# A change to a kernel

A Trainium2 kernel in raw Bass. Each change is traced through the code before it is run; then its result is given, and at the end why.

## The inputs

From the reference program:

~~~python
D_MODEL = 1024
BATCH = 1
SEQ = 256
DEPTH = 2
MLA_HEADS = 8
MLA_NOPE = 64
MLA_ROPE = 32
MLA_V = 64
MLA_QK = MLA_NOPE + MLA_ROPE
MLA_Q_RANK = 256
MLA_KV_RANK = 128
ROPE_THETA = 10000.0
Q_BLOCK = 128
MOBA_HEADS = 8
MOBA_HEAD_DIM = 64
MOBA_W = MOBA_HEADS * MOBA_HEAD_DIM
MOBA_BLOCK = 256
MOBA_TOPK = 3
MOBA_Q_CHUNK = 16
S5_GROUP = 16
S5_GROUPS = D_MODEL // S5_GROUP
S5_STATE = 64
S5_CHUNK = 128
DT_MIN = 1e-3
DT_MAX = 1e-1
D_FF = 4 * D_MODEL
EPS = 1e-6
N_EVEN = (DEPTH + 1) // 2
N_ODD = DEPTH // 2
IN_SIZES = [MLA_Q_RANK, MLA_KV_RANK, MLA_ROPE, MOBA_W, MOBA_W, MOBA_W]
IN_COLS = sum(IN_SIZES)
IN_SPLITS = [int(v) for v in np.cumsum(IN_SIZES)[:-1]]
MIX_WIDTH = MLA_HEADS * MLA_V + MOBA_W
DEPTH_2 = 1
D_MIX = D_MODEL
CONV_CH = D_MIX // 2
CONV_GROUPS = 8
CONV_K = 3
N_HEADS = 8
N_KV_HEADS = 2
HEAD_DIM = 64
ATTN_WIDTH = N_HEADS * HEAD_DIM
KV_WIDTH = N_KV_HEADS * HEAD_DIM
IN_WIDTH = 3 * CONV_CH + ATTN_WIDTH + 2 * KV_WIDTH
WINDOW = 128
BLOCK = 128
def setup_inputs(seed=0):
    out = dict(first_inputs(seed))
    for name, value in second_inputs(seed + 1).items():
        if name != "x":
            out[name + "_2"] = value
    return out
def setup_inputs(seed=0):
    import zlib
    import numpy as np
    out = dict(_drawn_inputs(seed))
    spreads = {}
    factors = {'mix_norm_g': 5.642,
     'g_cq': 8.0,
     'g_ckv': 8.0,
     'g_qn_mla': 8.0,
     'g_kn_mla': 8.0,
     'g_qn_moba': 8.0,
     'g_kn_moba': 8.0,
     'lam_re': 64.0,
     'lam_im': 30.368,
     'log_dt': 34.544,
     'b_re': 40.392,
     'b_im': 41.152,
     'c_re': 42.0,
     'c_im': 40.736,
     'b_ada_2': 3.953,
     'norm1_g_2': 2.674,
     'q_norm_g_2': 8.0,
     'k_norm_g_2': 8.0,
     'sinks_2': 200.0,
     'rel_bias_2': 11.591,
     'conv_out_g_2': 102.439,
     'attn_out_g_2': 100.492,
     'norm2_g_2': 30.16,
     'ffn_norm_g': 4.872,
     'peer_wq_2': 3.788,
     'peer_keys_2': 3.868,
     'peer_u_2': 4.853,
     'peer_v_2': 3.876}
    for name, (base, spread) in spreads.items():
        noise = np.random.default_rng([zlib.crc32(name.encode()), seed]).standard_normal(out[name].shape)
        drawn = base * np.exp(spread * noise) if base else spread * noise
        out[name] = jnp.asarray(drawn.astype(out[name].dtype))
    for name, factor in factors.items():
        out[name] = (out[name] * factor).astype(out[name].dtype)
    return out
~~~

## The kernel

This version passes the check below. Parts that the changes do not touch are left out, as marked.

~~~python
import math
from contextlib import ExitStack
import concourse.bass as bass
from concourse import mybir
import numpy as np
ALU = mybir.AluOpType
ACT = mybir.ActivationFunctionType
AX = mybir.AxisListType
F32 = mybir.dt.float32
F32R = mybir.dt.float32r
U32 = mybir.dt.uint32
I32 = mybir.dt.int32
NEG = -1.0e30
EPS = 1e-6
UNIT = 1024
NRAW = 4
NDEEP = 8
# ... lines 18 to 27 stand in the diff
OFF_GB = OFF_XR + 2048
OFF_HN = OFF_GB + 2048
OFF_SM = OFF_HN + 2048
def small_layout():
    cols = [("ident", 128), ("mixg", 16), ("lre", 32), ("lim", 32), ("ldt", 32), ("cmask", 128), ("iota", 128), ("bones", 128), ("ones", 1), ("eps", 1),
            ("cos", 32), ("sin", 32), ("iota16", 16), ("starts", 16), ("i32", 32),
            ("ffng", 16), ("n1g", 8), ("n2g", 8), ("gcq", 2), ("gckv", 1),
            ("gqmla", 1), ("gkmla", 1), ("gqmoba", 1), ("gkmoba", 1), ("qng", 1), ("kng", 1),
            ("bada", 32), ("bgate", 8), ("convw", 12), ("convg", 4), ("attng", 4),
            ("sinks", 8)]
    at, out = 0, {}
    for name, n in cols:
        out[name] = (at, n)
        at += n
    return out, at
SML, SMN = small_layout()
SM_FIRST = 240
OFF_ST = OFF_SM + SMN
NST = 480
# ... lines 47 to 81 left out
def weave(main, side):
    for _ in main:
        next(side, None)
def abreast(*gens):
    gens = list(gens)
    while gens:
        for g in list(gens):
            try:
                next(g)
            except StopIteration:
                gens.remove(g)
        yield
def run(steps):
    for _ in steps:
        pass
def build(nc, T, out):
    with ExitStack() as ctx:
        build_in(ctx, nc, T, out)
def build_in(ctx, nc, T, out):
    ar = ctx.enter_context(nc.sbuf_tensor("arena", [128, WORDS], F32))
    act_hl = ctx.enter_context(nc.sbuf_tensor("act_hi_lo", [128, 4096], F32R))
    hth, htl = act_hl[:, 0:2048], act_hl[:, 2048:4096]
    wh = ctx.enter_context(nc.sbuf_tensor("w_hi", [128, NHL * CUT], F32R))
    wl = ctx.enter_context(nc.sbuf_tensor("w_lo", [128, NHL * CUT], F32R))
    ps = [ctx.enter_context(nc.psum_tensor(f"ps{i}", [128, 512], F32)) for i in range(8)]
    signals = []
    def sem(name):
        return ctx.enter_context(nc.semaphore(name))
    def signal(name, kind=Signal):
        signals.append(kind(sem(name)))
        return signals[-1]
    ring_in = [sem(f"ring_in{i}") for i in range(NRAW)]
    deep_in = [sem(f"deep_in{i}") for i in range(NDEEP - NRAW)]
    x_in = [sem(f"x_in{t}") for t in range(2)]
    small_in, rest_in, rank_in, gate_bias_in = sem("small_in"), sem("rest_in"), sem("rank_in"), sem("gate_bias_in")
    parts_in = sem("parts_in")
    ssm_in, win_in, out_done = sem("ssm_in"), sem("window_bias_in"), sem("out_done")
    gather_in = [sem(f"gather_in{i}") for i in range(4)]
    ada_in = [sem(f"ada_in{i}") for i in range(4)]
    cond_in, keys_in = sem("cond_in"), sem("keys_in")
    w_used = signal("weights_used")
    turned = signal("turned")
    mm_done = signal("matmul_done")
    u_done = signal("up_units_done")
# ... lines 126 to 155 left out
    gated = signal("gated")
# ... lines 157 to 161 left out
    def V(off, *dims, p0=0, p1=128):
        n = 1
        for d in dims:
            n *= d
        ap = ar[p0:p1, off:off + n]
        if len(dims) == 2:
            ap = ap.rearrange("p (a b) -> p a b", a=dims[0])
        elif len(dims) == 3:
            ap = ap.rearrange("p (a b c) -> p a b c", a=dims[0], b=dims[1])
        return ap
    def sm(name, p1=128):
        o, n = SML[name]
        return ar[0:p1, OFF_SM + o:OFF_SM + o + n]
# ... lines 175 to 194 left out
    for j, n in enumerate((512, 512, 512, 416)):
        plan += [(f"w_in{j}", T[f"w_in{j}"][u], 2 * n, 2) for u in range(4)]
    plan += [("w_o", T["w_o"][u], UNIT, 2) for u in range(8)]
    for layer in range(2):
        plan += [(f"ff1_{layer}", T["w_ff1"][layer, u], UNIT, 2) for u in range(32)]
        plan += [(f"ff2_{layer}", T["w_ff2"][layer, u], UNIT, 2) for u in range(32)]
        if layer == 0:
            plan += [("w_glu", T["w_glu"][u], UNIT, 2) for u in range(16)]
    plan += [("w_qkv", T["w_qkv0"][u], UNIT, 2) for u in range(4)]
    plan += [("w_qkv", T["w_qkv1"][u], 512, 2) for u in range(4)]
    plan += [("w_conv", T["w_conv"][u], UNIT, 2) for u in range(12)]
    plan += [("w_out", T["w_out"][u], UNIT, 2) for u in (0, 2, 3, 4, 6, 1, 7, 5)]
    plan += [("peer_wq", T["peer_wq"][u], UNIT, 2) for u in range(16)]
    plan += [("peer_u", T["peer_u"][u], UNIT, 0) for u in range(128)]
    plan += [("peer_v", T["peer_v"][u], UNIT, 2) for u in range(128)]
    chunks = [(i, c) for i, x in enumerate(plan) for c in range(x[3])]
    end = {}
    for n, (i, _) in enumerate(chunks):
        end[plan[i][0]] = n + 1
    last_cut = {i: n for n, (i, _) in enumerate(chunks)}
# ... lines 215 to 221 stand in the diff
        if m < 0:
            return OFF_RING + (i % NRAW) * UNIT, ring_in[i % NRAW], i // NRAW + 1, i - NRAW
        if k < 3:
            return DEEP[k], deep_in[k], turn + 1, i - NDEEP if turn else None
        if k == 7:
            return DEEP[3], deep_in[3], turn + 1, i - NDEEP if turn else first_v - 1
        r = (first_v + k - 3) % NRAW
        loaded = (first_v - 1 - r) // NRAW + 1
        return OFF_RING + r * UNIT, ring_in[r], loaded + turn + 1, i - NDEEP if turn else first_v - NRAW + k - 3
    def raw(i):
        o = raw_place(i)[0]
        return ar[:, o:o + plan[i][2]]
    def raw_in(i):
        _, landed, count, _ = raw_place(i)
        return landed, 16 * count
    def raw_piece(n):
        i, c = chunks[n]
        w = plan[i][2] // plan[i][3]
        return raw(i)[:, c * w:(c + 1) * w]
    def cut_places(n):
        i, _ = chunks[n]
        w = plan[i][2] // plan[i][3]
        o = (n % NHL) * CUT
        return wh[:, o:o + w], wl[:, o:o + w]
    POOL_LOWS = (2, 5)
    ident = sm("ident")
    xr = V(OFF_XR, 2, 1024)
    hn = V(OFF_HN, 2, 1024)
# ... lines 250 to 259 left out
    def scale_at(s):
        return V(OFF_HN + 1536 if s == 2 else OFF_SCR, 2, 128)
    def turned_x(s, k):
        return pb(X_BANK[s][k // 2], 2, 2, 128)[:, k % 2]
    def x_gain(s):
        return sm("mixg")[:, 0:8] if s == 0 else sm("ffng")[:, 4 * (s - 1):4 * (s - 1) + 8]
# ... lines 266 to 345 left out
    def att_steps(att, *stages):
        for step in range(att.n + N_STAGES - 1):
            for k, f in sorted(stages, key=lambda x: -x[0]):
                if 0 <= step - k < att.n:
                    f(step - k)
# ... lines 351 to 359 left out
    gb = V(OFF_GB, 1, 1024)
# ... lines 361 to 371 left out
    def ada_due(step):
        return min(N_ADA, 50 * (step + 1) // 64)
# ... lines 374 to 379 left out
    Er, Ei = V(SROT, 32, 64), V(OFF_GB, 32, 64)
# ... lines 381 to 383 left out
    masked_b = V(OFF_HN, 32, 2, 32)
# ... lines 385 to 398 left out
    ident4 = sm("ident").rearrange("p (c j) -> p j c", j=4)
    def s5_turned(b):
        return [V(2048 + 512 * k, 8, 64) for k in range(4)]
    def s5_states(b):
        return [V(SIN + 2048 * b + 512 * k, 8, 64) for k in range(2)]
    def s5_backed(b):
        return [V(4096 + 2048 * (b % 2) + 512 * k, 8, 64) for k in range(4)]
    def s5_bent(b):
        return V(OFF_HN + 512 * b, 8, 64)
    def s5_turns(b):
        n = OFF_GB - SROT
        o = SROT - 20480 + 512 * b
        return V(20480, 2, n)[:, :, o:o + 512]
    X = V(0, 128, DV)
    hT5 = V(20480, 8, 256)
    QP, SCO = 28672, 24576
    hU = V(SCO, 8, DU)
    N_GROUPS = len(GROUPS)
    DOWN = [g for g in range(N_GROUPS) if GROUPS[g][0] >= DV]
    SHARED = [g for g in range(N_GROUPS) if GROUPS[g][0] < DV]
    DOWN = [g for g in DOWN if GROUPS[g][1] == 32] + [g for g in DOWN if GROUPS[g][1] < 32]
    SMALL = [g for g in range(N_GROUPS) if GROUPS[g][1] < 32]
    H_AT = [SCO + 3072, SCO + 2048, 22528, 23552, OFF_GB + 1024][:N_GROUPS][::-1]
    row_h = [V(o, 1024) for o in H_AT]
    row_acc, row_out = row_h, V(0, 8, 256)
    ROW_FIRST = [sum(n for _, n in GROUPS[:g]) for g in range(N_GROUPS + 1)]
    N_ROWS = ROW_FIRST[N_GROUPS]
# ... lines 426 to 432 stand in the diff
    part_pick = {g: V(9728 + 128 * i, 128) for i, g in enumerate(SMALL)}
    part_bank = {g: (7, 5, 4)[i] for i, g in enumerate(SMALL)}
    H_ORDER = [g for g in range(N_GROUPS) if GROUPS[g][1] == 32] + SMALL
    N_H = 2 * N_GROUPS
    N_H_FIRST = 6
# ... lines 438 to 444 stand in the diff
    def last_pass(kind, g):
        return nth[kind, ROW_FIRST[g + 1] - 1]
    def shared_group(s):
        return next(g for g in SHARED if GROUPS[g][0] <= 4 * s < GROUPS[g][0] + GROUPS[g][1])
    SUMS_AT = {g: sum(GROUPS[f][1] for f in DOWN if GROUPS[f][0] < GROUPS[g][0]) for g in DOWN}
    ROW_SUMS = {}
    for g in DOWN[:-1]:
        ROW_SUMS[min(62, 4 + 64 * (last_pass("v", g) + 1 - N_LATE) // (N_PASS - N_LATE)), 0] = g
    row_bank = (6, 7, 2, 3, 4, 5, 6, 7, 2, 3)
    def row_slot(g):
        return V(QP + 1024 * (g % 4), 1024)
    def pass_step(n):
        return 1 + 250 * (n - N_LATE) // (N_PASS - N_LATE)
    qp = V(QP, 16, 256)
    scs = V(SCO, 2, 16, 128)
    keys = V(18432, 16, 128)
    def score_bank(t, b):
        return 2 + (2 * b + 1 - t) % 4
    SEL, SEL2 = 13312, 10240
# ... lines 464 to 470 left out
    STEP, PX, PY = V(OFF_HN + 1024, 8, 16), V(OFF_HN + 1152, 128), V(OFF_HN + 1280, 128)
    RIA = [V(SEL2 + 512 + 128 * m, 128) for m in range(3)]
    SUM = V(SEL2 + 896, 8)
    TMP = [V(OFF_HN + 256 * m, 256) for m in range(2)]
    PICK_ROWS, PICK_EXP, PICK_END = 12, {1: 19, 0: 55}, {1: 24, 0: 56}
    iaT, ibT, gT = V(OFF_GB, 256), V(OFF_GB + 256, 256), V(OFF_GB + 512, 256)
    nib, ng = V(OFF_GB + 768, 64, 2), V(OFF_GB + 896, 64, 2)
    iota = sm("iota")
    ONES_AT = (OFF_HN, OFF_HN + 1024, OFF_GB + 1024)
    def one_hots(s):
        o = ONES_AT[s % len(ONES_AT)]
# ... lines 482 to 488 left out
    def spread_steps():
        n_left, s, emptied, known, late, due, queue = 4 * (64 - N_EARLY // 2), 0, 0, N_EARLY // 2, None, [], []
        n_spread = DV // 4
        i, row = 0, N_BETWEEN
        scatter = {GROUPS[g][0] // 4: g for g in SHARED}
        for j in range(N_EARLY // 2, 64):
            for n in range(4):
                yield "units", j, n
                if s < n_spread and (i + 1) * n_spread >= (s + 1) * (n_left - 12):
                    if len(due) == 2:
                        yield "spread", due[0]
# ... lines 500 to 508 left out
                elif s == n_spread and due:
                    yield "spread", due[0]
# ... lines 511 to 515 left out
                    yield "late", late, min(4 * emptied, DU)
                    known += 1
                    late = None
                if n == 3:
                    late = j
                if j == 63 and n == 1:
                    yield "cut",
                if (row - N_BETWEEN) * (n_left - 12) < (i - 3) * (N_LATE - N_BETWEEN) and row < N_LATE:
                    yield "row", row
                    row += 1
                i += 1
                if j == 63 and n == 2:
                    yield "first",
        assert row == N_LATE and emptied == n_spread
        yield "late", late, DU
    def sync_program(e):
        e.dma_start(V(OFF_SM, SM_FIRST), T["small"][:, 0:SM_FIRST]).then_inc(small_in, 16)
        e.wait_ge(x_in[0], 16)
        for i, (_, source, _, _) in enumerate(plan):
# ... lines 535 to 543 stand in the diff
                e.wait_ge(lo_cut.sem, last_cut[before] + 1)
            e.dma_start(raw(i), source).then_inc(landed, 16)
            if i == 2:
                e.dma_start(V(OFF_SM + SM_FIRST, SMN - SM_FIRST), T["small"][:, SM_FIRST:SMN]).then_inc(rest_in, 16)
            elif i == 5:
                e.dma_start(V(RANK, 2, 768), T["w_uq"].rearrange("k p n -> p k n")).then_inc(rank_in, 16)
                e.dma_start(V(RANK + 1536, 1024), T["w_ukv"]).then_inc(rank_in, 16)
    def tensor_program(e):
        at = dict(n=0)
        def mm(o, l, r, start, stop):
            return e.matmul(o, l, r, start=start, stop=stop)
        def three(o, l, r, start, stop):
            mm(o, l[0], r[0], start, False)
            mm(o, l[0], r[1], False, False)
            return mm(o, l[1], r[0], False, stop)
        def keep_busy(n, bk, what):
            for _ in range(n):
                e.transpose(pb(bk, 4, 128)[:, 0, :], what, what)
        def chunk(name):
# ... lines 563 to 771 left out
        def mix_out(name, ready, banks, side=iter(())):
# ... lines 773 to 778 left out
        def down_last(name, j, side):
# ... lines 780 to 782 left out
            def piece(i):
                while len(pieces) <= i:
# ... lines 785 to 802 left out
        def down(name, units, layer, ada=None, side=iter(())):
            for j in range(units // 2):
                if j == units // 2 - 1:
                    down_last(name, j, side)
                    continue
                hi, lo = HQ[j % 4]
                for m in range(2):
                    for hf in range(2):
                        h, l = chunk(name)
                        if m == 0 and hf == 0:
                            e.wait_ge(*alo_cut[name, j])
                        for t in range(2):
                            if j == 0 and m == 0:
                                bank[2 + 2 * t + hf].take(e, name)
                            at_t = slice(t * 128, (t + 1) * 128)
                            ins = three(pb(2 + 2 * t + hf, 512), (hi[:, m, at_t], lo[:, m, at_t]), (h, l),
                                        j == 0 and m == 0, False)
                        ins.then_inc(*w_used())
                        next(side, None)
                    if ada is not None:
                        ada(m)
        ada_at = dict(n=0)
        def ada_step(m):
            step = ada_at["n"]
            ada_at["n"] += 1
            if step in GATE_SPREAD:
                g = GATE_SPREAD[step]
# ... lines 830 to 835 left out
        def ffn(layer, side=iter(()), between=None):
# ... lines 837 to 849 left out
            down(f"ff2_{layer}", 32, layer, ada_step if layer == 1 else None, side)
# ... lines 851 to 988 left out
        def group_rms(c, at_row):
            s2 = V(at_row, 2, 256)
            bk = GROUP_BANK[c]
            ones = sm("bones").rearrange("p (g n) -> p g n", g=2)[:, :, 0]
# ... lines 993 to 1022 left out
        def pick():
            for t in (1, 0):
# ... lines 1025 to 1035 left out
                if t == 1:
                    e.wait_ge(parts_in, 16)
# ... lines 1038 to 1063 left out
        def rows_of(ns):
            for n in ns:
                g, bk, half = H_ORDER[n // 2], row_bank[n], n % 2
                first, tokens = GROUPS[g]
# ... lines 1068 to 1080 left out
        def scatter(g):
            first, n = GROUPS[g]
# ... lines 1083 to 1085 left out
        def row_sum(g, k):
            n, o = GROUPS[g][1], 2 * DV + SUMS_AT[g]
            if k == 0:
                e.wait_ge(*rows_v["pass", last_pass("v", g)])
# ... lines 1090 to 1093 left out
        def down_T(name):
            for j in range(63):
                hi, both_parts = HQ[j % 4][0], HQB[:, j % 4]
                for m in range(2):
# ... lines 1098 to 1100 left out
                    for hf in range(2):
# ... lines 1102 to 1104 left out
                        for b in ((0, 2, 3, 1) if first else range(4)):
# ... lines 1106 to 1108 left out
                            mm(pb(k, 2, DV), h[:, cols], both_parts[:, m, :, 0:DV], first, False)
                            ins = mm(pb(k, 2, DV)[:, 0, :], l[:, cols], hi[:, m, 0:DV], False, False)
                        ins.then_inc(*w_used())
            down_T_last(name)
        def down_T_last(name):
# ... lines 1114 to 1116 left out
            def piece(i):
                while len(pieces) <= i:
                    pieces.append(chunk(name))
                return pieces[i]
            for hf in range(2):
                for b in range(4):
                    k, cols = 4 * hf + b, slice(128 * b, 128 * b + 128)
                    for m in range(2):
                        h, l = piece(2 * m + hf)
                        mm(pb(k, 2, DV)[:, 0, :], l[:, cols], hi[:, m, 0:DV], False, False)
                        ins = mm(pb(k, 2, DV), h[:, cols], both_parts[:, m, :, 0:DV], False, m == 1)
                        if m == 0:
                            row_sum(DOWN[-1], k)
                    ins.then_inc(*mm_done("down bank", k))
        def back_to_tokens():
            for hf in range(2):
                for t in range(2):
                    bk = 4 * hf + t
                    for k in range(4 * hf, 4 * hf + 4):
                        e.wait_ge(*bank[k]["peer_v"])
# ... lines 1137 to 1152 left out
        side = rank_norms()
# ... lines 1154 to 1156 left out
        side = mla_prep()
# ... lines 1158 to 1185 left out
        side = abreast(window(), groups(gens))
# ... lines 1187 to 1199 left out
        side = pick()
        for j in range(N_EARLY // 2):
# ... lines 1202 to 1208 left out
        for what, *a in spread_steps():
# ... lines 1210 to 1216 left out
            elif what == "spread":
# ... lines 1218 to 1224 left out
                bank[bk].take(e, "spread", s)
                for k in range(4):
                    ins = mm(pb(bk, 4, 128)[:, k, :], oa[:, k, :], ob[:, k, :], True, True)
                ins.then_inc(*mm_done("spread", s))
        down_T("peer_v")
        back_to_tokens()
        assert at["n"] == len(chunks)
    def vector_program(e):
# ... lines 1233 to 1242 left out
        def cut_ahead():
            while at["cut"] <= min(at["n"] + AHEAD, at["last"]):
# ... lines 1245 to 1322 left out
        cosv = sm("cos").rearrange("p (t a d) -> p t a d", t=2, a=1)
        sinv = sm("sin").rearrange("p (t a d) -> p t a d", t=2, a=1)
# ... lines 1325 to 1341 left out
        def heads_sum(n, d, sq_at, event):
            r = stat(f"heads {event}", n)
            e.wait_ge(*squared["heads", event])
            e.tensor_reduce(r, V(sq_at, n, d), AX.X, ALU.add).then_inc(*stats("heads_sum", event))
# ... lines 1346 to 1391 left out
        def attention(name, att):
            def mask(u):
# ... lines 1394 to 1397 left out
                if c["bias"] is None:
                    e.tensor_reduce(nm, sp, AX.X, ALU.max, negate=True).then_inc(*masked(name, u))
# ... lines 1400 to 1435 left out
        def add_to_x(bk, t, j, event, gate=None):
# ... lines 1437 to 1440 left out
            tmp = V(OFF_HN + 1024 * t, 512)
# ... lines 1442 to 1471 left out
        def ada_step(m):
            step = ada_at["n"]
            ada_at["n"] += 1
            if step in GATE_WIDE:
                g = GATE_WIDE[step]
# ... lines 1477 to 1479 left out
            if step in GATE_ADDED:
                g = GATE_ADDED[step]
# ... lines 1482 to 1486 left out
            for n in range(ada_due(step - 1), ada_due(step)):
                ada_load(n)
        def ada_end():
            e.wait_ge(*ada_v["piece", N_ADA - 1])
            mod = modT.rearrange("p r k -> p (r k)")
            tt(mod, mod, sm("bada"), ALU.add).then_inc(*ada_v("mod"))
            tt(last_gate, last_gate, sm("bgate"), ALU.add).then_inc(*ada_v("last gate"))
# ... lines 1494 to 1496 left out
        def down(name, units, src_of, ada=None, side=iter(())):
            for j in range(units // 2):
                for m in range(2):
                    for hf in range(2):
                        if name != "peer_v" and j == units // 2 - 1 and m + hf > 0:
                            continue
                        chunk()
                        if m == 0 and hf == 0 and j + 1 < units // 2:
                            cut_pair(name, j + 1, src_of(j + 1))
                        next(side, None)
                    if ada is not None:
                        ada(m)
        def ffn(layer, side=iter(())):
# ... lines 1510 to 1530 left out
            down(f"ff2_{layer}", 32, lambda j: V(512 * j, 2, 256), ada_step if layer == 1 else None, side)
# ... lines 1532 to 1550 left out
        def s5_tables():
# ... lines 1552 to 1599 left out
            def double(k):
                n = 2 ** k
                lo, up = slice(0, n), slice(n, 2 * n)
                tm = Er[:, :, 2 * n:3 * n] if n < 32 else V(OFF_HN, 32, 32)
# ... lines 1604 to 1689 left out
        def glu():
            first = end["w_glu"] - 32
            for j in range(2):
# ... lines 1693 to 1695 left out
                def gated(j=j):
                    for t in range(2):
                        s = V(OFF_HN + 1024 * t, 512)
# ... lines 1699 to 1715 left out
        def conv_chunk(c):
            cw = sm("convw").rearrange("p (j c) -> p j c", j=3)
# ... lines 1718 to 1789 left out
        def pick(t):
# ... lines 1791 to 1835 left out
            for which, pf, row, op in ((0, PM, "starts", ALU.is_ge), (1, PJf, "iota16", ALU.is_equal)):
                if which == 1:
                    e.wait_ge(*pick_v["split_f", t])
                for q in range(2):
                    r, h4 = slice(64 * q, 64 * q + 64), slice(4 * q, 4 * q + 4)
                    tt(EQ[:, r, :], B(pf[:, r].unsqueeze(2), [128, 64, 16]),
                       B(sm(row).unsqueeze(1), [128, 64, 16]), op).then_inc(*pick_v("eq", t, which, q))
# ... lines 1843 to 1855 left out
                    e.tensor_reduce(RIA[which][:, r], EQ[:, r, :], AX.X, ALU.add).then_inc(*pick_v("sum", t, which, q))
# ... lines 1857 to 1862 left out
            e.tensor_reduce(SUM, R3, AX.X, ALU.add).then_inc(*pick_v("gate_sum", t))
# ... lines 1864 to 1868 left out
            itv = V(OFF_GB, 3, 256)[:, :, t * 128:(t + 1) * 128]
# ... lines 1870 to 1872 left out
        def one_hot(s):
            oa, ob = one_hots(s)
            if s >= len(ONES_AT):
                e.wait_ge(*mm_done["spread", s - len(ONES_AT)])
# ... lines 1877 to 1885 left out
        def scatter(g):
            first, n = GROUPS[g]
# ... lines 1888 to 1894 left out
            tt(row_wide.rearrange("p (a b) -> p a b", a=parts), B(row_a[:, own].unsqueeze(1), [128, parts, n]),
               B(part_own[n].unsqueeze(2), [128, parts, n]), ALU.mult).then_inc(*rows_v("wide", g))
            e.wait_ge(*mm_done["scatter", g])
            e.tensor_copy(gT[:, first:first + n], pb(6, 512)[:, 0:n]).then_inc(bank[6].sem, 1)
        def empty_gates(s, cols):
# ... lines 1900 to 1903 left out
            xs = X[:, 0:cols, 4 * s:4 * s + 4]
            e.wait_ge(*mm_done["spread", s])
            e.wait_ge(*bank[(cols // 2 - 1) % 2]["u", cols // 2 - 1])
            ins = tt(xs, gv[:, 0:cols, :], xs, ALU.mult)
            if cols < 128:
                ins.then_inc(*gated("spread", s))
            else:
                ins.then_inc(bank[bk].sem, 1)
        def u_late(j, to):
            bk = j % 2
            w = V(OFF_SCR, 2, 256)[:, :, 0:to]
            xs = X[:, 2 * j:2 * j + 2, :]
            e.wait_ge(*bank[bk]["u", j])
            tt(xs[:, :, 0:to], xs[:, :, 0:to], w, ALU.mult).then_inc(*gated("u", j))
        def row_indices():
            for g in range(N_GROUPS):
                if g in SMALL:
                    continue
                first = GROUPS[g][0] - 128
# ... lines 1923 to 1928 left out
            for i, g in enumerate(SMALL):
                n, parts = GROUPS[g][1], 128 // GROUPS[g][1]
                own[g] = V((OFF_HN + 512, 9216, OFF_HN)[i], 3, parts, n)
                three[g] = V((OFF_HN + 896, 9600, OFF_HN + 384)[i], 3, n)
                e.wait_ge(*mm_done["parts", g])
                tt(own[g], pb(part_bank[g], 3, parts, n), B(part_own[n].unsqueeze(1).unsqueeze(3), [128, 3, parts, n]),
                   ALU.mult).then_inc(bank[part_bank[g]].sem, 1)
            for g in SMALL:
                e.wait_ge(*bank[part_bank[g]]["parts", g])
                e.tensor_reduce(three[g], own[g].rearrange("p m a b -> p m b a"), AX.X,
# ... lines 1939 to 1947 left out
        def row_pass(n):
            kind, p = passes[n]
# ... lines 1950 to 1961 left out
            if kind == "u":
                ins = e.scalar_tensor_tensor(out=slot, in0=slot, scalar=1.0, in1=row_h[g], op0=ALU.mult,
# ... lines 1964 to 1966 left out
            else:
                e.wait_ge(*rows_v["pass", nth["v", p - 1]])
                ins = stt(row_acc[g], slot, a, row_acc[g], ALU.mult, ALU.add)
            ins.then_inc(*rows_v("pass", n))
        def row_passes():
            step = 0
            for n in range(N_LATE, N_PASS):
                while step < pass_step(n):
                    step += 1
# ... lines 1976 to 1984 left out
        for k, _ in enumerate(lin_tok()):
            if k == 4:
                mean_square(0)
            elif k == 5:
                e.wait_ge(*got_rest)
                for n, d in (("gqmla", 96), ("gqmoba", 64), ("qng", 64)):
                    ts(sm(n), sm(n), float(d) ** -0.5, None, ALU.mult).then_inc(*gains(n))
                ts(less_sinks, sm("sinks"), -1.0, None, ALU.mult).then_inc(*gains("sinks"))
# ... lines 1993 to 1995 left out
        side = rank_norms()
# ... lines 1997 to 2004 left out
        side = prepare()
        weave(lin_tok(cut=2), side)
        for k, _ in enumerate(lin_tok()):
            next(side, None)
            if k == 6:
                e.wait_ge(w_used.sem, end["w_in3"])
                e.tensor_copy(mask_r, B(sm("cmask").unsqueeze(1), [128, 2, 128])).then_inc(*masked("mask"))
# ... lines 2012 to 2024 left out
        stt(gsc, modT[:, 1, :], 1.0, sm("n1g"), ALU.add, ALU.mult).then_inc(*gains("norm1"))
# ... lines 2026 to 2029 left out
        gens = {c: group_rms(c, yT[:, c:c + 2, :], sm("convg")[:, c:c + 2], 3072 + 256 * c) for c in (0, 2)}
        for c in (0, 2):
            gens[4 + c] = group_rms(4 + c, oT2[:, c:c + 2, :], sm("attng")[:, c:c + 2], 10240 + 256 * c)
        side = abreast(window(), groups(gens))
# ... lines 2034 to 2046 left out
        stt(gsc, modT[:, 3, :], 1.0, sm("n2g"), ALU.add, ALU.mult).then_inc(*gains("norm2"))
        e.wait_ge(*gains["norm2"])
        norm(5, gsc, modT[:, 2, :])
        side = pick(1)
# ... lines 2051 to 2057 left out
        for i, _ in enumerate(pick(0)):
            if n < N_FIRST and (i - 4) * N_FIRST >= 36 * n:
                row_pass(n)
                n += 1
        assert n == N_FIRST
# ... lines 2063 to 2068 left out
        for n in range(N_FIRST, N_BETWEEN):
            if n == N_BETWEEN - 1:
                one_hot(2)
            row_pass(n)
        for what, *a in spread_steps():
            if what == "ones" and a[0] >= N_ONES:
# ... lines 2075 to 2082 left out
            elif what == "first":
                cut_pair("peer_v", 0, X[:, 0:2, :])
# ... lines 2085 to 2089 left out
        down("peer_v", 128, lambda j: X[:, 2 * j:2 * j + 2, :], side=row_passes())
        for k in range(8):
            e.wait_ge(*copied["row_out", k])
            stt(row_out[:, k, 0:DV], pb(k, 2, DV)[:, 0, :], last_gate[:, k:k + 1], row_out[:, k, 0:DV], ALU.mult,
# ... lines 2094 to 2100 left out
    def scalar_program(e):
# ... lines 2102 to 2109 left out
        def cut_ahead():
            while at["cut"] <= min(at["n"] + AHEAD, at["last"]):
# ... lines 2112 to 2115 left out
                if n >= NHL:
                    e.wait_ge(w_used.sem, n - NHL + 1)
# ... lines 2118 to 2140 left out
        def rows_roots(s, scratch, name):
            st = stat(f"norm{s}", 5)
            act(st[:, 4:5], sm("ones")[:, 0:1], ACT.Sqrt)
# ... lines 2144 to 2234 left out
        def scale_heads(src, n, d, sq_at, event, before=None):
# ... lines 2236 to 2254 left out
        def prepare():
# ... lines 2256 to 2275 left out
            for t in range(2):
                yield from heads_T(8, 96, t, kt1, sm("gkmla", 96), None, "mla", "k", t)
# ... lines 2278 to 2281 left out
            yield from heads_T(8, 96, 0, qt1, sm("gqmla", 96), "gqmla", "mla", "q", 0)
            heads_root(8, ("moba", 1, 0))
            heads_root(8, ("moba", 1, 1))
            act(stat("exp table", 1), sm("ones")[:, 0:1], ACT.Exp)
            yield from heads_T(8, 96, 1, qt1, sm("gqmla", 96), "gqmla", "mla", "q", 1)
        def moba_prep():
            for which, dst, g in ((1, kt2, "gkmoba"), (0, qt2, "gqmoba")):
                for t in range(2):
                    yield from heads_T(8, 64, t, dst, sm(g, 64), "gqmoba" if which == 0 else None, "moba", which, t)
# ... lines 2291 to 2328 left out
        def mix_out(side=iter(()), left=0, begun=0):
# ... lines 2330 to 2333 left out
        def ada_fetch(n):
            if n < N_ADA:
                if n >= 4:
                    e.wait_ge(*ada_v["piece", n - 4])
                e.dma_start(ada_slot(n), T["w_ada"][n]).then_inc(ada_in[n % 4], 16)
# ... lines 2339 to 2343 left out
        def down(name, units, src_of, ready, ada=None, side=iter(())):
            e.wait_ge(w_used.sem, end[name] - len_of[name])
            for j in range(units // 2):
                for m in range(2):
                    for hf in range(2):
                        if name != "peer_v" and j == units // 2 - 1 and m + hf > 0:
                            continue
                        chunk()
                        if m == 0 and hf == 0 and j + 1 < units // 2:
                            cut_pair(name, j + 1, src_of(j + 1), ready)
                        next(side, None)
                    if ada is not None:
                        ada(m)
        def ffn(layer, x_ready, side=iter(())):
# ... lines 2358 to 2389 left out
            down(f"ff2_{layer}", 32, lambda j: V(512 * j, 2, 256), ready, ada_step if layer == 1 else None, side)
# ... lines 2391 to 2397 left out
        def s5_tables():
# ... lines 2399 to 2408 left out
            def spread(w, r, ri, g):
# ... lines 2410 to 2419 left out
            for r in range(4):
                spread(0, r, 0, 0)
                yield
                spread(0, r, 0, 1)
# ... lines 2424 to 2428 left out
                spread(0, r, 1, 0)
                yield
                spread(0, r, 1, 1).then_inc(*tab_a("out", r))
# ... lines 2432 to 2437 left out
                spread(1, r, 0, 0)
                yield
                spread(1, r, 0, 1)
# ... lines 2441 to 2444 left out
                spread(1, r, 1, 0)
                yield
                spread(1, r, 1, 1).then_inc(*tab_a("wide b", r))
# ... lines 2448 to 2501 left out
        def glu():
            for j in range(2):
                def gates(j=j):
                    e.wait_ge(w_used.sem, end["w_glu"] - 16 + 8 * j)
                    for t in range(2):
# ... lines 2507 to 2509 left out
                        act(V(OFF_HN + 1024 * t, 512), pb(bk, 512), ACT.Sigmoid).then_inc(bank[bk].sem, 1)
# ... lines 2511 to 2535 left out
        def window():
# ... lines 2537 to 2546 left out
            for t in range(2):
                run(heads_T(4, 64, t, qt3[:, 0:4], sm("qng", 64), "qng", "window", "q", t, 0))
                run(heads_T(2, 64, t, kt3, sm("kng", 64), None, "window", "k", t))
                yield
            for t in range(2):
                run(heads_T(4, 64, t, qt3[:, 4:8], sm("qng", 64), "qng", "window", "q", t, 1))
            yield
            yield from attention("window", window_att)
        def group_rms(c, src, at_row, ready):
# ... lines 2556 to 2561 left out
            act(r, pb(bk, 8), ACT.Sqrt, bias=sm("eps")).then_inc(bank[bk].sem, 1)
# ... lines 2563 to 2568 left out
        def pick():
            R3 = RIA[2].rearrange("p (h k) -> p h k", h=8)
            for t in (1, 0):
                for n in range(PICK_EXP[t]):
                    if t == 1 and n == PICK_ROWS - 2:
                        for g in SMALL:
                            first, m = GROUPS[g]
# ... lines 2576 to 2595 left out
        def one_hot(s):
            oa, ob = one_hots(s)
            if s >= len(ONES_AT):
                e.wait_ge(*mm_done["spread", s - len(ONES_AT)])
# ... lines 2600 to 2610 left out
        def copy_rest(waiting):
            for s, cols in waiting:
                if s >= DU // 4:
                    bk = 2 + s % 4
                    e.wait_ge(*mm_done["spread", s])
                    copy(X[:, :, 4 * s:4 * s + 4], pb(bk, 4, 128).rearrange("p t b -> p b t")).then_inc(bank[bk].sem, 1)
                elif cols < 128:
                    bk = 2 + s % 4
                    gv = pb(bk, 4, 128).rearrange("p t b -> p b t")
                    e.wait_ge(*gated["spread", s])
                    copy(X[:, cols:128, 4 * s:4 * s + 4], gv[:, cols:128, :]).then_inc(bank[bk].sem, 1)
            waiting.clear()
        def u_early(j):
            e.wait_ge(*u_done["unit", 2 * j + 1])
            act(X[:, 2 * j:2 * j + 2, 0:DU], pb(j % 2, 2, DU), ACT.Gelu_apprx_tanh).then_inc(bank[j % 2].sem, 1)
        scratch = dict(used=None)
        def u_late(j, to):
            bk = j % 2
            e.wait_ge(*u_done["unit", 2 * j + 1])
            if to < DU:
                ins = act(X[:, 2 * j:2 * j + 2, to:DU], pb(bk, 2, DU)[:, :, to:DU], ACT.Gelu_apprx_tanh)
# ... lines 2632 to 2637 left out
        def rows_of_h(ns):
            e.wait_ge(*pick_v[("axis", 1, 14), 4, 1])
            for n in ns:
                e.wait_ge(*mm_done["rows", n])
                half = slice(512 * (n % 2), 512 * (n % 2) + 512)
                copy(row_h[H_ORDER[n // 2]][:, half], pb(row_bank[n], 512)).then_inc(bank[row_bank[n]].sem, 1)
        def row_gelu(g):
            products = row_a[:, ROW_FIRST[g]:ROW_FIRST[g + 1]]
            e.wait_ge(*rows_v["pass", last_pass("u", g)])
            act(products, products, ACT.Gelu_apprx_tanh).then_inc(*bent("rows", g))
        for t in range(2):
            e.dma_start(xr[:, t, :], T["x"][128 * t:128 * t + 128, :]).then_inc(x_in[t], 16)
# ... lines 2650 to 2663 left out
        side = rank_norms()
# ... lines 2665 to 2671 left out
        side = prepare()
# ... lines 2673 to 2687 left out
        rows_roots(2, OFF_HN, "ff2_0")
# ... lines 2689 to 2706 left out
        side = abreast(window(), groups(gens))
# ... lines 2708 to 2728 left out
        side = pick()
        for j in range(N_EARLY // 2):
# ... lines 2731 to 2739 left out
        after_products = {last_pass("u", g) + 2: g for g in range(N_GROUPS)}
        for n in range(N_BETWEEN):
            if n in after_products:
                row_gelu(after_products[n])
        def ready(j):
            if j == 0:
                e.wait_ge(*gated["spread", DU // 4 - 1])
                e.wait_ge(*bank[2 + (DV // 4 - 1) % 4]["spread", DV // 4 - 1])
            elif j == 1:
                e.wait_ge(*gated["u", 63])
        for what, *a in spread_steps():
            if what == "units":
                copy_rest(waiting)
            elif what == "row" and a[0] in after_products:
                row_gelu(after_products[a[0]])
            elif what == "cut":
                at["last"] = end["peer_wq"] + 1
                cut_ahead()
            elif what == "first":
                copy_rest(waiting)
                cut_pair("peer_v", 0, X[:, 0:2, :], ready)
            elif what == "ones":
                one_hot(*a)
            elif what == "empty":
                waiting.append(a)
            elif what == "late":
# ... lines 2766 to 2772 stand in the diff
                scale=last_gate[:, k:k + 1])
            act(row_out[:, k, DV:256], ps[k][:, 2 * DV:2 * DV + 256 - DV], ACT.Copy,
                scale=last_gate[:, k:k + 1]).then_inc(*copied("row_out", k))
        for hf in range(2):
            for t in range(2):
                e.wait_ge(*x_added["peer", t, hf])
                e.dma_start(out[0, 128 * t:128 * t + 128, 512 * hf:512 * hf + 512],
                            xr[:, t, 512 * hf:512 * hf + 512]).then_inc(out_done, 16)
        e.wait_ge(out_done, 64)
    def gpsimd_program(e):
        def tt(o, a, b, op):
            return e.tensor_tensor(o, a, b, op)
        e.wait_ge(*got_small)
        def lows(s):
            hT = V(20480, 8, 256)
            for k in POOL_LOWS:
                e.wait_ge(*ahi_cut["norm", s, k])
                tt(HL[:, k, :], hT[:, k, :], HH[:, k, :].bitcast(F32), ALU.subtract).then_inc(*alo_pool("norm", s, k))
        def ts(o, a, s1, s2, op0, op1=None):
            return e.tensor_scalar(o, a, s1, s2, op0, op1) if op1 is not None else e.tensor_scalar(o, a, s1, None, op0)
        step = dict(n=0)
        def then(ins):
            ins.then_inc(*tab_p("step", step["n"]))
            e.wait_ge(*tab_p["step", step["n"]])
            step["n"] += 1
        def s5_powers():
            L, LI, LT = sm("lre"), sm("lim"), sm("ldt")
# ... lines 2800 to 2893 left out
        e.dma_start(V(SROT, 1024), T["b5"]).then_inc(ssm_in, 16)
        e.dma_start(V(SOWN + 2048, 512), T["g5"]).then_inc(ssm_in, 16)
        e.dma_start(V(SROT + 1024, 1024), T["c5"]).then_inc(ssm_in, 16)
        e.dma_start(V(SK, 100), T["k5"]).then_inc(ssm_in, 16)
# ... lines 2898 to 2906 left out
        e.wait_ge(*ssm_v["back", 3])
        e.dma_start(V(OFF_GB, 1024), T["gb"]).then_inc(gate_bias_in, 16)
        e.dma_start(cond_rows, T["c_rows"]).then_inc(cond_in, 16)
        e.wait_ge(*mm_done["s5_y", 3])
        e.dma_start(V(WB, 2048), T["wbias"]).then_inc(win_in, 16)
        e.dma_start(V(WB + 2048, 256), T["wmask"]).then_inc(win_in, 16)
        e.wait_ge(*got_win)
        for h in range(8):
            ins = tt(wb[:, h, :], wb[:, h, :], V(WB + 2048, 256), ALU.add)
        ins.then_inc(*win_p("bias"))
        e.wait_ge(*win_p["bias"])
        for u in range(2):
            e.dma_start(keys[:, 8 * u:8 * u + 8, :], T["keys"][u].rearrange("p (a b) -> p a b", a=8)).then_inc(keys_in, 16)
        lows(4)
        for c, j in enumerate((1, 2, 4, 5)):
            cg, hh, bg, y = cvT[:, 3 * c, :], cvT[:, 3 * c + 1, :], cvT[:, 3 * c + 2, :], yT[:, c, :]
            e.wait_ge(*bank[6 + j % 2]["conv", j])
            tt(cg, cg, hh, ALU.mult).then_inc(*conv_p("product", c))
            e.wait_ge(*conv_v["tap0", c])
# ... lines 2926 to 2932 stand in the diff
            if n >= 4:
                e.wait_ge(*rows_v["pass", n - 4])
            e.indirect_dma_start(row_slot(n), None, T[f"{kind}_rows"],
                                 bass.IndirectOffsetOnAxis(ap=row_at[:, p:p + 1].bitcast(U32), axis=0)
                                 ).then_inc(gather_in[n % 4], 16)
        def one_hot(s):
            oa, ob = one_hots(s)
            if s >= len(ONES_AT):
                e.wait_ge(*mm_done["spread", s - len(ONES_AT)])
            if s >= DU // 4:
                e.wait_ge(*bank[6]["scatter", shared_group(s)])
            for k in range(1, 3):
                if one_hot_by(s, k) == "pool":
                    n = 4 * s + k
                    ins = e.tensor_scalar(ob[:, k, :], iota, ibT[:, n:n + 1], gT[:, n:n + 1], ALU.is_equal, ALU.mult)
            ins.then_inc(*ones_p("b", s))
        e.wait_ge(*pick_v["rows"])
        for n in range(N_FIRST + 4):
            gather(n)
        e.wait_ge(*bank[6]["picked", 0])
        one_hot(0)
        for n in range(N_FIRST + 4, N_BETWEEN + 3):
            if n == N_FIRST + 6:
                one_hot(1)
            if n == N_BETWEEN + 2:
                one_hot(2)
            gather(n)
        for what, *a in spread_steps():
            if what == "ones" and a[0] >= N_ONES:
# ... lines 2962 to 2964 left out
        for n in range(N_LATE + 3, N_PASS):
# ... lines 2966 to 2990 left out
def _cols(v, n):
    return np.ascontiguousarray(v.reshape(n, 128).T)
# ... lines 2993 to 3002 left out
def _bucket(dist):
    d = np.maximum(dist, 1).astype(np.float32)
    large = 16 + (np.log(d / np.float32(16)) / np.float32(math.log(8.0)) * np.float32(16)).astype(np.int32)
    return np.where(dist < 16, dist, np.minimum(large, 31))
def _arrays(a):
    f = np.float32
    p = np.arange(128)
    sml = {}
    sml["ident"] = np.eye(128, dtype=f)
    sml["cmask"] = np.where(p[None, :] <= p[:, None], 0.0, NEG).astype(f)
    sml["iota"] = np.broadcast_to(p.astype(f), (128, 128))
    sml["bones"] = np.where(p[None, :] // 64 == p[:, None] // 64, 1.0 / 64, 0.0).astype(f)
    sml["ones"] = np.ones((128, 1), f)
    sml["eps"] = np.full((128, 1), EPS, f)
    inv = f(10000.0) ** (-np.arange(16, dtype=f) / f(16))
    ang = np.arange(256, dtype=f)[:, None] * inv[None, :]
    for n, fn in (("cos", np.cos), ("sin", np.sin)):
        sml[n] = fn(ang).astype(f).reshape(2, 128, 16).transpose(1, 0, 2).reshape(128, 32)
    sml["iota16"] = np.broadcast_to(np.arange(16, dtype=f), (128, 16))
# ... lines 3022 to 3039 left out
    st = lambda v: v.reshape(32, 128).T
# ... lines 3041 to 3043 left out
    small = np.concatenate([np.broadcast_to(sml[n], (128, w)).astype(f) for n, (_, w) in SML.items()], 1)
# ... lines 3045 to 3063 left out
    r["c5"] = c.reshape(2, 32, 2, 16, 64).transpose(2, 4, 0, 1, 3).reshape(128, 1024)
    g = a["mix_norm_g"][1]
    r["g5"] = np.broadcast_to(g.reshape(32, 2, 1, 16).transpose(1, 2, 0, 3), (2, 64, 32, 16)).reshape(128, 512)
    d = np.stack([a["d_skip"][0], g]).reshape(2, 32, 32).transpose(2, 0, 1).reshape(32, 64)
    own = (p[:, None] // 64 == np.arange(2)[None, :]).astype(f)
    r["k5"] = np.concatenate([np.tile(np.eye(32, dtype=f), (4, 1)), np.tile(d, (4, 1)), own, -own], 1)
    w = a["w_in_2"][0]
    order = [w[:, off + 128 * k:off + 128 * k + 128] for k in range(4) for off in (512, 1024, 0)]
    r["w_conv"] = _units_T(np.concatenate(order, 1))
    r["w_qkv0"] = _units_tok(w[:, 1536:2048])
    r["w_qkv1"] = _units_tok(w[:, 2048:], 256)
    r["w_out"] = _units_tok(a["w_out_2"][0])
    dist = p[:, None] + 128 - np.arange(256)[None, :]
    r["wbias"] = a["rel_bias_2"][_bucket(np.maximum(dist, 0))].transpose(0, 2, 1).reshape(128, 2048)
    r["wmask"] = np.where((dist >= 0) & (dist < 128), 0.0, NEG).astype(f)
    r["peer_wq"] = _units_T(a["peer_wq_2"][0])
    r["keys"] = a["peer_keys_2"][0].transpose(3, 1, 0, 2).reshape(128, 2, 1024).transpose(1, 0, 2)
    u = a["peer_u_2"][0].reshape(128, 128, 8, 128)
    r["peer_u"] = u.transpose(1, 3, 2, 0).reshape(128, 128, 1024)
    r["peer_v"] = a["peer_v_2"][0].reshape(128, 128, 1024).transpose(1, 0, 2)
# ... lines 3084 to 3090 stand in the diff
def kernel(**inputs):
    import concourse.bacc as _bacc
    from concourse import mybir as _mybir
    from concourse.bass_utils import run_bass_kernel_spmd as _run
    nc = _bacc.Bacc("TRN2", target_bir_lowering=False, num_devices=1)
    arrays = _arrays({k: np.asarray(v) for k, v in inputs.items()})
    T = {}
    feed = {}
    for name, v in arrays.items():
        feed[f"in_{name}"] = v
        T[name] = nc.dram_tensor(f"in_{name}", v.shape, _mybir.dt.from_np(v.dtype), kind="ExternalInput").ap()
    out = nc.dram_tensor("out_0", (1, 256, 1024), F32, kind="ExternalOutput").ap()
    build(nc, T, out)
    r = _run(nc, [feed], core_ids=[0])
    return r.results[0]["out_0"]
~~~

## The check

Each version is built for the chip and then run in the instruction-level simulator with its race detector on. The run must end, and the outputs must be finite and agree with the reference within bounds. A version can fail by a data race, a semaphore race, a deadlock, NaN or inf, wrong values, a read of memory that it has not written, or a refusal by the build. The simulator fills memory that was never written with NaN and refuses most reads of bytes that still belong to an earlier tile.

## Change 1, to the kernel above

~~~diff
--- before.py
+++ after.py
@@ -18,10 +18,10 @@
 CUT = 512
 NHL = 4
 AHEAD = 3
-N_EARLY = 50
+N_EARLY = 46
 DU = 152
-DV = 176
-GROUPS = ((152, 8), (160, 16), (176, 16), (192, 32), (224, 32))
+DV = 192
+GROUPS = ((152, 8), (160, 32), (192, 32), (224, 32))
 OFF_X = 0
 OFF_RING = 32768
 OFF_XR = OFF_RING + NRAW * UNIT
@@ -215,7 +215,7 @@
     len_of = {name: sum(plan[i][0] == name for i, _ in chunks) for name in end}
     first_u = next(i for i, x in enumerate(plan) if x[0] == "peer_u")
     first_v = next(i for i, x in enumerate(plan) if x[0] == "peer_v")
-    DEEP = (OFF_GB + 1024, OFF_HN, OFF_HN + 1024, 24576)
+    DEEP = (OFF_HN, OFF_HN + 1024, OFF_GB + 1024, 24576)
     def raw_place(i):
         m = i - first_v
         turn, k = divmod(m, NDEEP)
@@ -426,7 +426,7 @@
     row_g, row_a = [stat(f"rows {n}", N_ROWS) for n in ("gates", "products")]
     row_at = V(OFF_SM + SML["mixg"][0], 112)[:, 0:N_ROWS]
     row_wide = sm("cmask")
-    part_own = {16: sm("bones")[:, 0:8], 8: sm("bones")[:, 24:40]}
+    part_own = {16: sm("bones")[:, 0:8], 8: sm("bones")[:, 24:40], 32: sm("bones")[:, 48:52]}
     part_sum = {32: sm("i32"), 16: sm("bones")[:, 8:24], 8: sm("bones")[:, 40:48]}
     PART_AT = (12288, 8192, 11264)
     part_h = {g: V(PART_AT[i], 8, 128) for i, g in enumerate(SMALL)}
@@ -438,7 +438,7 @@
     passes = [("u", p) for p in range(N_ROWS)]
     passes += [("v", p) for g in DOWN for p in range(ROW_FIRST[g], ROW_FIRST[g + 1])]
     nth = {x: n for n, x in enumerate(passes)}
-    N_PASS, N_FIRST, N_BETWEEN, N_LATE, N_ONES = len(passes), 16, 23, 108, 3
+    N_PASS, N_FIRST, N_BETWEEN, N_LATE, N_ONES = len(passes), 16, 23, 88, 3
     U_COPY = N_EARLY + 4
     def row_group(p):
         return sum(p >= f for f in ROW_FIRST[1:N_GROUPS])
@@ -535,9 +535,8 @@
             _, landed, _, before = raw_place(i)
             if i == 1:
                 e.wait_ge(x_in[1], 16)
-            if i == first_v:
-                for s in range(DV // 4 - len(ONES_AT), DV // 4):
-                    e.wait_ge(*mm_done["spread", s])
+            if first_v <= i < first_v + len(ONES_AT):
+                e.wait_ge(*mm_done["spread", DV // 4 - len(ONES_AT) + i - first_v])
             if before is not None and before >= 0 and plan[before][0] == "peer_u":
                 e.wait_ge(*u_done["unit", before - first_u])
             elif before is not None and before >= 0:
@@ -2766,7 +2765,15 @@
                 copy_rest(waiting)
                 u_late(*a)
         at["last"] = len(chunks) - 1
-        down("peer_v", 128, lambda j: X[:, 2 * j:2 * j + 2, :], ready)
+        def late_gelus():
+            step = 0
+            for g in range(N_GROUPS):
+                if last_pass("u", g) + 2 >= N_LATE:
+                    while step < pass_step(last_pass("u", g)) + 6:
+                        step += 1
+                        yield
+                    row_gelu(g)
+        down("peer_v", 128, lambda j: X[:, 2 * j:2 * j + 2, :], ready, side=late_gelus())
         for k in range(8):
             e.wait_ge(*mm_done["down bank", k])
             act(row_out[:, k, 0:DV], pb(k, 2, DV)[:, 1, :], ACT.Copy,
@@ -2926,7 +2933,7 @@
             tt(y, y, bg, ALU.mult).then_inc(*conv_p("gated", c))
         for c in (6, 2):
             e.wait_ge(*mm_done["group_wide", c])
-        e.dma_start(sm("bones")[:, 0:48], T["part_own"]).then_inc(parts_in, 16)
+        e.dma_start(sm("bones")[:, 0:52], T["part_own"]).then_inc(parts_in, 16)
         lows(5)
         def gather(n):
             kind, p = passes[n]
@@ -3084,7 +3091,8 @@
     r["part_own"] = np.concatenate([p[:, None] // 16 == np.arange(8)[None, :],
                                     p[:, None] % 16 == np.arange(16)[None, :],
                                     p[:, None] // 8 == np.arange(16)[None, :],
-                                    p[:, None] % 8 == np.arange(8)[None, :]], 1).astype(f)
+                                    p[:, None] % 8 == np.arange(8)[None, :],
+                                    p[:, None] // 32 == np.arange(4)[None, :]], 1).astype(f)
     r["u_rows"] = a["peer_u_2"][0].reshape(128, 128, 1024).transpose(1, 0, 2).reshape(16384, 1024)
     r["v_rows"] = r["peer_v"].reshape(16384, 1024)
     return {k: np.ascontiguousarray(v) for k, v in r.items()}
~~~

### Trace

1. The hunks in order.
   - Constants: `N_EARLY` 50 to 46, `DV` 176 to 192, and four `GROUPS` in place of five. This touches `X`, `row_h`, the passes and the banks.
   - `DEEP`: the first three slots are permuted.
   - `part_own`: gains key 32, at bones columns 48:52.
   - `N_LATE`: 108 to 88.
   - Sync: waits on `mm_done["spread", ...]` become one per slot.
   - Scalar: `late_gelus` runs as a side generator of `down`.
   - Pool: the part_own DMA grows to 52 columns.
   - Host: the array gains four columns.

2. Derived numbers.
   - `N_GROUPS` = 4, first rows are 0, 8, 40, 72, and `N_ROWS` = 104, inside the 112 columns of `row_at`.
   - `SHARED` = [0, 1], `DOWN` = [2, 3], `SMALL` = [0].
   - Passes: 104 of kind u plus 64 of kind v, so `N_PASS` = 168.
   - Last u passes are 7, 39, 71 and 103.

3. DEEP against the one-hots. `ONES_AT` is (OFF_HN, OFF_HN+1024, OFF_GB+1024). The last three spreads are s = 45, 46, 47, with s % 3 = 0, 1, 2. Sync waits for 45 at first_v, 46 at first_v+1 and 47 at first_v+2. The new `DEEP` order gives exactly OFF_HN, OFF_HN+1024 and OFF_GB+1024. Each load therefore follows the matmul that read its slot, and the later loads come after all three waits on the same issuing program. Closed.

4. PSUM columns in the down phase. `pb(k, 2, DV)` uses 384 fp32 columns. The row sums start at 2·DV = 384 and span 256−192 = 64, ending at 448, inside the 512 of one bank. `SUMS_AT` is 0 and 32. Closed.

5. part_own. The host array is 8+16+16+8+4 = 52 columns, and the DMA writes `bones[:, 0:52]`, so key 32 reads 48:52, the new four. The scatter of group 1 has parts = 4, n = 32 and product width 128, which is the width of `cmask`. The tensor program's `e.wait_ge(parts_in, 16)` is still met by one DMA. The bones readers are the group_rms matmuls; the Pool waits on group_wide 6 and 2 stand as before. Closed as far as the printed lines go.

6. late_gelus. Only group 3 satisfies 103+2 ≥ 88; group 2 gives 73, so it is handled as a "row" step. `pass_step(103)` = 1 + 250·15//80 = 47, so the generator yields 53 times before `row_gelu(3)`. That call waits for `rows_v["pass", 103]`. Vector reaches pass 103 in its own side run near step 47. The first v pass of group 3 is 104+32 = 136, at step 1+250·48//80 = 151, well after. Could the ring stall between them? Scalar sits at chunk 53 and vector at 47 without needing this gelu. Closed.

7. Where does `X` now end? `X = V(0, 128, DV)` covers 128·192 = 24576 words, 0 to 24575. With `DV` = 176 it ended at 22528. The addresses just above are taken by `H_AT = [SCO + 3072, SCO + 2048, 22528, 23552, OFF_GB + 1024][:N_GROUPS][::-1]`. With SCO = 24576 and four groups this gives row_h[0] = 23552, row_h[1] = 22528, row_h[2] = 26624 and row_h[3] = 27648. The first two now lie inside `X`. Block 118 of `X` begins at 118·192 = 22656, inside row_h[1] (22528 to 23551).

8. Are those two dead before `X` is written there? Group 0 uses passes 0 to 7, all issued before `N_FIRST` = 16, so row_h[0] is finished with. Group 1 uses passes 8 to 39. Vector issues passes only up to 22 before `spread_steps`, as `for n in range(N_FIRST, N_BETWEEN)` with `N_BETWEEN` = 23 shows. Passes 23 to 39 come as "row" steps inside it, each with `in1=row_h[g]`, g = 1, reading all 1024 words.

9. First trips of `spread_steps`. j starts at 23 and n_left = 4·(64−23) = 164, so n_left−12 = 152 and n_spread = 48. Spread s = 0 is due when (i+1)·48 ≥ 152, so from i = 3; s = 1 follows from i = 6 and s = 2 from i = 9. Rows go when (row−23)·152 < (i−3)·65: row 23 at i = 4, row 24 at i = 6, row 25 at i = 8. Row 39 needs 16·152 = 2432 < 65(i−3), so i = 41. By then about 13 values of s are due, less the short queue between due and emptied.

10. What does emptying s write? Vector: `xs = X[:, 0:cols, 4 * s:4 * s + 4]`. Scalar in `copy_rest`, for cols < 128: `copy(X[:, cols:128, 4 * s:4 * s + 4], gv[:, cols:128, :])`. Together they cover all 128 blocks. Near the start few up units are known (about 23 pairs), so cols is far below 118 and the scalar copy takes the upper blocks. For s = 0 it writes words 22656 to 22659, 22848 to 22851 and so on, within row_h[1].

11. Does a wait order that copy against passes 24 to 39? The copy waits on `gated["spread", s]`, which puts it after earlier vector work only. The printed part of `row_pass` shows no wait on `bank[2 + s % 4]`. Lines inside `row_pass` are left out, but a wait placed there could only put the read after the overwrite. The "row" step right after an "empty" runs on vector while scalar, at its next "units", does the copy. The later vector wait `bank[bk]["u", j]` in `u_late` orders some later reads after the copy, too late for the pass in between. The Trainium skill's overview says engines run in parallel and meet only through semaphores, so this pair is unordered.

12. Middle and last trips. Around s = 6 the passes are still in group 1, so the clash can repeat for later s, up to about 12. Even where ordered, the gates have replaced parts of h in row_h[1], so products of group 1 for tokens 160 to 191 are wrong. At j = 59, `u_late` writes blocks 118 and 119, when rows are near 81; row_h[1] is dead then. Groups 2 and 3 at 26624 and 27648 stay clear of `X`, of `hU` (24576 to 25791) and of `DEEP[3]` (24576 to 25599).

13. Weighing. The slot permutation, bank columns, part columns and late gelus close. The enlarged `X` over row_h[1] does not. The scalar gate copies write words that vector passes 24 to 39 read with nothing between them, and the race detector should report this before the damaged values reach the output. Wrong values are the second consequence. The forecast is a data race in SBUF.

Verdict before the run: it fails with a data race (chance of passing: 6 in 100).

### Result

The version failed with a data race.

~~~text
RaceCondition: Single-core race (core 0)
READ(arena) without proper synchronization with prior op WRITE(arena) which is Activation instruction #978, but this READ is only synchronized with Activation instructions through #973.
Prior Instruction I-3131 : ACT Activation wait:S[gated]>=3 out=[dt.float32@arena_set+9988:[[44863, 128], [192, 76], [1, 4]]] in=[dt.float32@ps3_set+52:[[512, 128], [1, 76], [128, 4]], 0, 1, 0] func=ActivationFunctionType.Copy  update:S[bank3_empty]++1
Current Instruction I-8116 : DVE TensorScalarPtr wait:S[gather_in0]>=128 out=[dt.float32@arena_set+28672:[[44863, 128], [1, 1024]], dt.float32@arena_set+44027:[[44863, 128], [1, 1]]] in=[dt.float32@arena_set+28672:[[44863, 128], [1, 1024]], 1, dt.float32@arena_set+22528:[[44863, 128], [1, 1024]]] op0=AluOpType.mult reverse0=False op1=AluOpType.mult reverse1=False apply_transpose=False is_tensor_scalar_addr=False is_scalar_tensor_tensor=True is_tensor_tensor_scan=False negate_second_output=False  update:S[rows_vector]++1
~~~

## Trying a fix

Steps 7 to 11 found this fault. The prior write is the scalar copy into `X`, stride 192 and 76 blocks from word 9988; the unsynchronized read is a vector u pass whose `in1` is row_h[1] at 22528. All group 1 passes, 8 to 39, must precede the first spread.

~~~diff
--- before.py
+++ after.py
@@ -439,5 +439,5 @@
     passes += [("v", p) for g in DOWN for p in range(ROW_FIRST[g], ROW_FIRST[g + 1])]
     nth = {x: n for n, x in enumerate(passes)}
-    N_PASS, N_FIRST, N_BETWEEN, N_LATE, N_ONES = len(passes), 16, 23, 88, 3
+    N_PASS, N_FIRST, N_BETWEEN, N_LATE, N_ONES = len(passes), 16, 40, 88, 3
     U_COPY = N_EARLY + 4
     def row_group(p):
~~~

Vector now runs passes 0 to 39 before `spread_steps`, so each copy that waits on `gated["spread", s]` follows the last read of row_h[1]. The pool loop and the scalar gelu at row 41 follow the constant. The 48 rows left reach 88 by i = 152 of 164, so the assertion holds. A left-out line tied to the old 23, or a later fault of the new groups, is the remaining risk. Chance of passing: 77 in 100.

The patched version passed the check.

The pass shows that it is enough to issue every group 1 pass before `spread_steps` while `row_h[1]` lies in `X`. It cures the fault, untried on a chip, and takes passes 23 to 39 out of `spread_steps`. The try's "must precede the first spread" is too strong: the reads have to precede only the first write into `row_h[1]`, which comes when a spread is emptied, and moving `row_h[1]` out of `X` would also do. The fixed 40 equals `ROW_FIRST[2]`, and writing that instead would keep it just past the last group 1 pass when the sizes in `GROUPS` change.

## Why change 1 failed

Bytes shared by two buffers need every read of the old contents ordered before the first new write to those bytes. In the first kernel `X` ended at 22528, where the lowest `row_h` began, so disjoint bytes protected it. A chip would be harmed: gate values replace h still to be read, and the Trainium skill's overview says that engines run in parallel and meet only through semaphores. Not run on a chip.

The trace in hindsight. The forecast was right. Steps 7 to 11 decided it: the overlap, then the missing wait. Step 13's "vector passes 24 to 39 read with nothing between them" is too wide: spread 0 comes no earlier than i = 9, after passes 24 and 25 (i = 6 and 8), and `gated` orders its copy behind them. The patched version rests on that same order. Step 12's "up to about 12" should be 9, since emptying lags three behind, and "rows are near 81" should be 84 at i = 148; both conclusions stand. Step 11 rested partly on left-out lines of `row_pass`; the message settles that no wait there covers the copy.

To carry over. When a constant widens a buffer inside a hand-laid arena, recompute its end and compare it with every fixed offset above it. Then check whether each overlapped buffer is still read after the first write to the widened part, and what wait orders the two.
